# A change to a kernel

A Trainium2 kernel in raw Bass. Each change is traced through the code before it is run; then its result is given, and at the end why.

## The inputs

From the reference program:

~~~python
D_MODEL = 1024
BATCH = 1
SEQ = 128
DEPTH = 2
DEC_BATCH = 1
DEC_SEQ = 256
PAST_LEN = 128
GRID_W = 64
ROPE_BASE = 10000.0
NORM_EPS = 1e-6
N_EVEN = (DEPTH + 1) // 2
N_ODD = DEPTH // 2
D_HALF = D_MODEL // 2
A_HEAD = 64
A_HEADS = D_HALF // A_HEAD
A_DECAY_LORA = 64
A_ICLR_LORA = 64
A_GATE_LORA = 128
GN_EPS = 64e-5
CONV_W = 3
C_HEADS = 8
C_HD = D_MODEL // C_HEADS // 2
Q_BLOCK = 128
P_HEADS = 8
P_NKEYS = 128
P_EXPERTS = P_NKEYS * P_NKEYS
P_QDIM = 256
P_TOPK = 16
P_BLOCK = 128
EVEN_SPLITS = [D_HALF, D_HALF, D_HALF, A_DECAY_LORA, A_ICLR_LORA, A_GATE_LORA, D_HALF, D_HALF, D_HALF]
EVEN_IN = 3 * D_HALF + A_DECAY_LORA + A_ICLR_LORA + A_GATE_LORA + 3 * D_HALF
ODD_IN = 3 * D_MODEL
kernel_name = "hybrid_rwkv7_shortconv_diffattn_peer_dit_step"
~~~

The reference program's inputs, by name, type and shape:

~~~text
x_prompt: float32 [1, 128, 1024]
x_sample: float32 [1, 256, 1024]
c: float32 [1, 1024]
state_rwkv: float32 [1, 1, 2, 8, 64, 64]
cache_k: float32 [1, 1, 128, 8, 2, 64]
cache_v: float32 [1, 1, 128, 8, 128]
c_ctx: float32 [1024]
w_ada: float32 [2, 1024, 6144]
b_ada: float32 [2, 6144]
norm_mix: float32 [2, 1024]
norm_ffn: float32 [2, 1024]
w_in_even: float32 [1, 1024, 3328]
rwkv_w0: float32 [1, 2, 512]
rwkv_w_up: float32 [1, 2, 64, 512]
rwkv_a0: float32 [1, 2, 512]
rwkv_a_up: float32 [1, 2, 64, 512]
rwkv_g_up: float32 [1, 128, 512]
rwkv_k_k: float32 [1, 512]
rwkv_k_a: float32 [1, 512]
rwkv_r_k: float32 [1, 8, 64]
rwkv_ln_g: float32 [1, 512]
rwkv_ln_b: float32 [1, 512]
conv_w: float32 [1, 3, 512]
w_out_even: float32 [1, 1024, 1024]
w_in_odd: float32 [1, 1024, 3072]
diff_lam: float32 [1, 4, 64]
diff_subln: float32 [1, 128]
w_out_odd: float32 [1, 1024, 1024]
peer_w_q: float32 [2, 1024, 2048]
peer_sub_keys: float32 [2, 8, 2, 128, 128]
peer_u: float32 [2, 16384, 1024]
peer_v: float32 [2, 16384, 1024]
final_norm: float32 [1024]
~~~

## The kernel

This version passes the check below. Parts that the changes do not touch are left out, as marked.

~~~python
import math
from contextlib import ExitStack
# ... lines 3 to 8 stand in the diff
AX_X = mybir.AxisListType.X
P = 128
D = 1024
DC = D // P
NT = 3
T = NT * P
COND = [0, 1, 1]
# ... lines 16 to 22 stand in the diff
GBLK = 16
NBLK = T // GBLK
GJ = 8
NORM_EPS = 1e-6
GN_EPS = 64e-5
LAM_INIT = 0.8 - 0.6 * math.exp(-0.3)
N_MIX_IN = [26, 24]
LAYER_TILES = [48 + n + 8 + 16 + 2 * NJ for n in N_MIX_IN]
# ... lines 31 to 44 left out
def stage_tiles(layer):
    at = sum(LAYER_TILES[:layer])
    out = {}
    for name, n in (("ada", 48), ("mix_in", N_MIX_IN[layer]), ("mix_out", 8), ("query", 16), ("peer", 2 * NJ)):
# ... lines 49 to 54 stand in the diff
    shape[axis] = n
    return a.broadcast_to(shape)
def build(nc, A):
# ... lines 58 to 68 stand in the diff
        silu_c = sb("silu_c", [P, DC, 2])
        mods = sb("mods", [P, 48, 2])
        mod_scale = sb("mod_scale", [P, 2, DC, 2])
# ... lines 72 to 78 stand in the diff
            return const[:, CONST[name], :]
        def ft(name, i=0, n=1):
            return feats[:, FEAT[name] + i:FEAT[name] + i + n]
        def area(at, *dims):
            n = 1
            for d_ in dims:
                n *= d_
            ap = arena[:, at:at + n]
            if len(dims) == 2:
                ap = ap.rearrange("p (a b) -> p a b", a=dims[0])
            elif len(dims) == 3:
                ap = ap.rearrange("p (a b c) -> p a b c", a=dims[0], b=dims[1])
# ... lines 91 to 97 stand in the diff
        dirv = [area(9984 + d * 6144, 4, NF, T) for d in range(2)]
        KAP, BET, GAM, RHO = range(4)
# ... lines 100 to 119 left out
        lora = hTf[:, 0:1024].rearrange("p (d n) -> p d n", d=2)
        gup = hTf[:, 1024:1536]
        scan_mask = hTf[:, 1536:1536 + T]
        sfin = hTf[:, 2048:2560].rearrange("p (d f v) -> p d f v", d=2, f=NF)
# ... lines 124 to 129 stand in the diff
        cv = area(10240, D)
        orow = area(11264, NT, D)
        yT_odd = area(14336, DC, T)
# ... lines 133 to 142 left out
        acts = area(0, LAG, T)
        qT = area(12288, 16, T)
        skT = area(18432, 16, P)
        selp = area(12288, 2, 1024)
# ... lines 147 to 156 stand in the diff
        tv = area(SM + 768, NH, TOPK)
        ti = area(SM + 896, NH, TOPK).bitcast(U32)
        tab = area(SM + 1024, 2, 128).bitcast(U32)
        tabf = area(SM + 1280, 2, 128)
        sel3 = area(SM + 1536, 3, 128)
        gsum = area(SM + 1920, 2, 8)
        fin_g = area(20480, D)
# ... lines 164 to 169 stand in the diff
        cond_sig = sem("cond_sig")
        silu_ready = sem("silu_ready")
        mods_ready = sem("mods_ready")
        x_updated = sem("x_updated")
# ... lines 174 to 176 left out
        hT_by_act = sem("hT_by_act")
        hT_by_dve = sem("hT_by_dve")
# ... lines 179 to 225 left out
        keys_in = sem("keys_in")
# ... lines 227 to 238 left out
        g_in = [sem(f"g_in{i}") for i in range(2)]
        gelu_done = sem("gelu_done")
        ga_ready = sem("ga_ready")
# ... lines 242 to 249 left out
        def _(sp):
            sp.dma_start(feats[:, :], A["feats"]).then_inc(params_in, 16)
            sp.dma_start(const[:, :, :], A["const"]).then_inc(params_in, 16)
# ... lines 253 to 297 stand in the diff
                g = g0 + k
                pe.wait_ge(landed[g % RING], 16 * (g // RING + 1) + it * 16)
                return ring[:, g % RING, :].rearrange("p (c n) -> p c n", c=DC)
            def ada(layer):
                if layer == 0:
                    pe.wait_ge(silu_ready, 1)
                for n in range(48):
                    w = tile_landed(stage_tiles(layer)["ada"], n)
                    for c in range(DC):
# ... lines 307 to 312 stand in the diff
                for t in range(NT):
                    pe.wait_ge(xn_ready, NT * n + t + 1)
                    for hf in range(2):
                        for c in range(4):
                            mm = pe.transpose(ps[:, 2 * t + hf, c * P:(c + 1) * P],
                                              xn[:, t, (4 * hf + c) * P:(4 * hf + c + 1) * P], ident)
                        mm.then_inc(xT_ready, 1)
                pe.wait_ge(hT_by_act, NT * (n + 1))
# ... lines 321 to 332 stand in the diff
                        g = g0 + nb * 4 + q
                        pe.wait_ge(landed[g % RING], 16 * (g // RING + 1))
                        w = ring[:, g % RING, :].rearrange("p (c n) -> p c n", c=2)
                        for cc in range(2):
                            c = 2 * q + cc
                            for t in range(NT):
                                mm = pe.matmul(ps[:, 3 * nb + t, :], act[:, c, t * P:(t + 1) * P], w[:, cc, :],
                                               start=(c == 0), stop=(c == DC - 1))
                        mm.then_inc(multiplied, 1)
# ... lines 342 to 369 left out
            def rwkv_units():
# ... lines 371 to 379 left out
                for q, (d, t) in enumerate(UNITS):
                    ts = slice(t * P, (t + 1) * P)
# ... lines 382 to 397 left out
                    base = n[0]
# ... lines 399 to 526 left out
            def peer(layer):
                at = stage_tiles(layer)["peer"]
                pe.wait_ge(keys_in, 16 * (layer + 1))
                pe.wait_ge(gate_taken, 8 * (layer + 1))
                for t in range(NT):
                    for b in range(4):
# ... lines 533 to 536 left out
                        for c in range(4):
                            hj = 4 * b + c
                            mm = pe.matmul(ps[:, b, c * P:(c + 1) * P], qT[:, hj, t * P:(t + 1) * P], skT[:, hj, :],
# ... lines 540 to 551 stand in the diff
                        u_tile((at + 8 * t, k), k, 0, U0 + 8 * t, 0, first=(layer == 0 and t == 0 and k < 2))
                    if t == NT:
                        break
# ... lines 555 to 569 left out
                    gate_groups(G0, G0 == 0)
# ... lines 571 to 609 stand in the diff
                at = stage_tiles(layer)
                if layer:
                    pe.wait_ge(x_updated, 12)
# ... lines 613 to 620 left out
                    pe.wait_ge(y_even_ready, 1)
# ... lines 622 to 628 stand in the diff
                row_project(at["mix_out"], mix_y(layer))
                norm_T(2 * layer + 1)
                project(at["query"], 16, proj_base(layer))
                gate_rows(2 * layer + 1)
                peer(layer)
        @block.scalar
        def _(act):
            order = [0]
            def chained(ins):
# ... lines 638 to 643 stand in the diff
                        act.wait_ge(x_in, 32)
                    else:
                        act.wait_ge(x_updated, 6 * (n - 1) + 3 + t + 1)
                    col = NT * n + t
                    chained(act.activation(xn[:, t, :], x[:, t, :], ACT.Square, accum_out=norm_ss[:, col:col + 1]))
                    act.activation(norm_std[:, col:col + 1], norm_ss[:, col:col + 1], ACT.Sqrt, scale=1.0 / D,
                                   bias=ft("eps", 0)).then_inc(std_ready, 1)
            def norm_evac(n):
# ... lines 652 to 654 left out
                    act.wait_ge(outs_done, 32)
# ... lines 656 to 668 stand in the diff
                act.activation(proj[0:HD, WA, :], proj[0:HD, WA, :], ACT.Tanh).then_inc(lora_act, 1)
                act.activation(proj[:, GD, :], proj[:, GD, :], ACT.Sigmoid).then_inc(lora_act, 1)
                for m in range(20):
# ... lines 672 to 678 left out
                    else:
                        act.activation(gT[:, f, :], ps[:, m % 4, 0:T], ACT.Copy).then_inc(lora_taken, 1)
# ... lines 681 to 683 left out
                for d in range(2):
                    act.wait_ge(q_ready, d + 1)
                    dv = dirv[d]
                    for dst, src, sg in (((RHO, qs, -1.0), (KAP, ql, -1.0), (GAM, qs, 1.0)) if d == 0 else
                                         ((RHO, ql, 1.0), (KAP, qs, 1.0), (GAM, ql, -1.0))):
                        act.activation(dv[:, dst], src, ACT.Exp, scale=sg).then_inc(exp_ready, 1)
# ... lines 690 to 694 left out
            def attention():
                for n in range(6):
                    act.wait_ge(multiplied, stage_tiles(1)["mix_in"] + 16 + 4 * (n // 3) + 4)
                    act.activation(vrow[:, n % 3, 512 * (n // 3):512 * (n // 3) + 512], ps[:, n, :], ACT.Copy).then_inc(v_taken, 1)
                for hf in range(2):
                    act.wait_ge(krow_ps, hf + 1)
                    act.activation(krow[:, hf * 512:(hf + 1) * 512], ps[:, 6 + hf, :], ACT.Copy).then_inc(krow_ready, 1)
# ... lines 702 to 712 left out
                for n in range(24):
# ... lines 714 to 718 left out
                    nb = 1 if n < NH else NT
                    act.activation(pT[:, n % 2, 0:nb, :], ps[:, 4 + n % 2, 0:nb * P].rearrange("p (a b) -> p a b", a=nb),
                                   ACT.Copy).then_inc(pT_taken, 1)
                act.wait_ge(on_sums, 1)
                act.activation(oss, oss, ACT.Sqrt, scale=1.0 / P, bias=ft("eps", 0)).then_inc(on_root, 1)
                for b in range(6):
                    act.wait_ge(oT_ready, b + 1)
                    for c in range(4):
                        ins = act.activation(yT_odd[:, 4 * (b % 2) + c, (b // 2) * P:(b // 2 + 1) * P],
                                             ps[:, b, c * P:(c + 1) * P], ACT.Copy, scale=lamc[:, 3:4])
                    ins.then_inc(y_odd_ready, 1)
            def peer(layer):
                at = stage_tiles(layer)["peer"]
# ... lines 732 to 748 stand in the diff
                    act.wait_ge(gexp_in, NT * layer + t + 1)
# ... lines 750 to 770 left out
                load_g(0, 0)
                load_g(1, 1)
                with act.Fori(0, (NJ - LAG) // LAG) as r:
                    with act.Fori(0, 2) as i2:
# ... lines 775 to 788 stand in the diff
                at = stage_tiles(layer)
# ... lines 790 to 804 left out
        def _(dve):
            order = [0]
            def chained(ins):
                order[0] += 1
                ins.then_inc(dve_order, 1)
                dve.wait_ge(dve_order, order[0])
            def tt(out, a, b, op):
                return dve.tensor_tensor(out, a, b, op)
            def modulation(layer):
                dve.wait_ge(multiplied, stage_tiles(layer)["ada"] + 48)
                if layer:
                    dve.wait_ge(x_updated, 12)
# ... lines 817 to 837 left out
            def norm_evac(n):
# ... lines 839 to 841 left out
                    dve.wait_ge(outs_done, 32)
# ... lines 843 to 852 stand in the diff
                for q in range(4):
# ... lines 854 to 861 left out
            def residual(n, bank, ready):
                dve.wait_ge(gate_taken, 4 * (n + 1))
                for nb in range(2):
                    dve.wait_ge(multiplied, ready[nb])
                    for t in range(NT):
                        cols = slice(512 * nb, 512 * nb + 512)
                        tmp = upd[:, (NT * nb + t) % 2, :]
                        if NT * nb + t >= 2:
# ... lines 870 to 875 stand in the diff
                chained(tt(z, z, y, ALU.mult))
# ... lines 877 to 879 left out
                for w, lo in ((0, 1), (8, 0)):
                    for f in range(NF):
                        for a, b in ((0, P), (P, T)):
                            out = y[:, f, a + 1:b] if lo else y[:, f, a:b - 1]
                            src = z[:, f, a:b - 1] if lo else z[:, f, a + 1:b]
# ... lines 885 to 933 left out
            def rwkv_units():
# ... lines 935 to 943 left out
                for q, (d, t) in enumerate(UNITS):
# ... lines 945 to 947 left out
                    for hf in range(2):
# ... lines 949 to 951 left out
                        tt(mat[:, hf, XTM], bc(ident, 1, 4), mat[:, hf, XTM], ALU.subtract).then_inc(fill_taken, 1)
                    for hf in range(2):
                        b = four(filled())
                        chained(tt(mat[:, hf, XM], b, bc(lvl[:, d, 0, :], 1, 4), ALU.mult))
                        tt(mat[:, hf, XM], bc(ident, 1, 4), mat[:, hf, XM], ALU.subtract).then_inc(fill_taken, 1)
# ... lines 957 to 959 left out
                    for lv in range(1, LEVELS):
                        for hf in range(2):
                            tt(mat[:, hf, PM], four(filled()), bc(lvl[:, d, lv, :], 1, 4), ALU.mult).then_inc(fill_taken, 1)
                        for which in ((XM, XTM) if lv < LEVELS - 1 else (XTM,)):
                            for hf in range(2):
                                tt(mat[:, hf, which], mat[:, hf, which], four(filled()), ALU.subtract).then_inc(fill_taken, 1)
# ... lines 966 to 1006 left out
            def attention():
# ... lines 1008 to 1057 left out
                chained(dve.reciprocal(oss, oss))
                for t in range(NT):
# ... lines 1060 to 1066 stand in the diff
                        ins = dve.max(sv[:, hj, lo], s[:, hj, :])
                    chained(ins)
                    for hj in range(16):
                        ins = dve.max_index(si[:, hj, lo], sv[:, hj, lo], s[:, hj, :])
# ... lines 1071 to 1078 left out
                for r in range(2):
                    lo = slice(8 * r, 8 * r + 8)
# ... lines 1081 to 1090 left out
                tt(tv, tv, bc(gsum[:, 1, :], 2, TOPK), ALU.subtract).then_inc(gexp_in, 1)
# ... lines 1092 to 1096 left out
                for w in range(2):
                    for hh in range(2):
# ... lines 1099 to 1102 left out
                        src = bc(sif4[:, 4 * hh:4 * hh + 4, w, :], 2, TOPK)
# ... lines 1104 to 1110 left out
                dve.tensor_copy(selT, ps[:, 4, 0:3 * P].rearrange("p (w t) -> p w t", w=3)).then_inc(selT_taken, 1)
# ... lines 1112 to 1127 left out
            def peer(layer):
                dve.wait_ge(scores_taken, 12 * (layer + 1))
                for t in range(NT):
                    rank(layer, t)
                    spread(layer, t)
# ... lines 1133 to 1159 stand in the diff
            for layer in range(2):
                at = stage_tiles(layer)
# ... lines 1162 to 1167 stand in the diff
                    rwkv_units()
                    group_norm()
                else:
                    attention()
                gate_rows(2 * layer)
                mo = at["mix_out"]
# ... lines 1174 to 1179 stand in the diff
                residual(2 * layer + 1, lambda nb, t: 2 * t + nb, (end, end))
# ... lines 1181 to 1186 stand in the diff
            pool.dma_start(scan_mask, A["scan_mask"]).then_inc(lora_in, 16)
            pool.wait_ge(prep_done, 1)
            pool.dma_start(s0, A["state"]).then_inc(state_in, 16)
            for d in range(2):
                pool.wait_ge(state_ready, d + 1)
# ... lines 1192 to 1197 stand in the diff
            pool.dma_start(ropec, A["rope"]).then_inc(caches_in, 16)
            pool.dma_start(lamv, A["diff_lam"].partition_broadcast(P)).then_inc(caches_in, 16)
            pool.wait_ge(krow_ready, 2)
            pool.dma_start(A["out_k"], krow).then_inc(outs_done, 16)
            pool.wait_ge(v_taken, 6)
            pool.dma_start(A["out_v"], vrow[:, 0, :]).then_inc(outs_done, 16)
# ... lines 1204 to 1209 stand in the diff
            pool.dma_start(A["y_prompt"], xn[:, 0, :]).then_inc(outs_done, 16)
            pool.wait_ge(xn_ready, NT * 4 + 3)
            pool.dma_start(A["y_sample"].rearrange("(t p) d -> p t d", p=P), xn[:, 1:3, :]).then_inc(outs_done, 16)
            pool.wait_ge(outs_done, 96)
def kernel(**inputs):
# ... lines 1215 to 1220 left out
    def stationary(w):
        n = w.shape[1] // P
        return w.reshape(DC, P, n, P).transpose(2, 1, 0, 3).reshape(n, P, D)
    def moving(w):
        return w.reshape(4, 2, P, 2, 512).transpose(3, 0, 2, 1, 4).reshape(8, P, D)
    arr = {}
    cond = np.stack([z["c_ctx"], z["c"][0]])
    b_ada = z["b_ada"].reshape(2, 48, P).transpose(2, 0, 1).reshape(P, 96)
    feats = [cols(z["rwkv_w0"]), cols(z["rwkv_a0"]), cols(z["rwkv_k_k"]), cols(z["rwkv_k_a"]), cols(z["rwkv_r_k"]),
             cols(z["rwkv_ln_g"]), cols(z["rwkv_ln_b"]), cols(z["conv_w"]), cols(z["norm_mix"]), cols(z["norm_ffn"]),
             b_ada, cond.reshape(2, DC, P).transpose(2, 1, 0).reshape(P, 16), cols(z["diff_subln"]),
             np.tile(np.array([[NORM_EPS, GN_EPS]], np.float32), (P, 1))]
# ... lines 1233 to 1238 left out
    for base in (0, HD):
# ... lines 1240 to 1243 left out
    consts = {"ident": eye, "ones": np.ones((P, P), np.float32),
              "head_ones": (a[:, None] // HD == a[None, :] // HD).astype(np.float32),
              "iota": np.tile(a.astype(np.float32), (P, 1)), "rot": rot, "upper": up, "lower": up.T,
# ... lines 1247 to 1249 left out
    for lv in range(LEVELS):
        b = 1 << lv
        off = ((a[:, None] // (2 * b) == a[None, :] // (2 * b)) & (a[:, None] // b > a[None, :] // b)).astype(np.float32)
# ... lines 1253 to 1259 left out
    cs = np.stack([np.cos(ang), np.sin(ang)]).transpose(2, 0, 1)
# ... lines 1261 to 1274 left out
    for layer in range(2):
        arr[f"ada{layer}"] = stationary(z["w_ada"][layer])
        arr[f"query{layer}"] = stationary(z["peer_w_q"][layer])
        arr[f"mix_out{layer}"] = moving(z["w_out_even" if layer == 0 else "w_out_odd"][0])
        arr[f"u{layer}"] = z["peer_u"][layer].reshape(P, NJ, DC, P).transpose(1, 3, 2, 0).reshape(NJ, P, D)
# ... lines 1280 to 1286 stand in the diff
    for k, v in arr.items():
        A[k] = nc.dram_tensor(f"in_{k}", v.shape, mybir.dt.from_np(v.dtype), kind="ExternalInput").ap()
    outs = {"y_prompt": (P, D), "y_sample": (2 * P, D), "out_state": (2, P, NF, HD), "out_k": (P, D), "out_v": (P, D)}
    for k, shape in outs.items():
        A[k] = nc.dram_tensor(k, shape, F32, kind="ExternalOutput").ap()
# ... lines 1292 to 1297 left out
~~~

## The check

Each version is built for the chip and then run in the instruction-level simulator with its race detector on. The run must end, and the outputs must be finite and agree with the reference within bounds. A version can fail by a data race, a semaphore race, a deadlock, NaN or inf, wrong values, a read of memory that it has not written, or a refusal by the build. The simulator fills memory that was never written with NaN and refuses most reads of bytes that still belong to an earlier tile.

## Change 1, to the kernel above

~~~diff
--- before.py
+++ after.py
@@ -3,6 +3,7 @@
 import concourse.bass as bass
 from concourse import mybir
 F32 = mybir.dt.float32
+F32R = mybir.dt.float32r
 U32 = mybir.dt.uint32
 ALU = mybir.AluOpType
 ACT = mybir.ActivationFunctionType
@@ -16,7 +17,8 @@
 NH = 8
 HD = 64
 NF = 4
-RING = 8
+RING = 4
+UNROLL = 8
 LAG = 32
 NJ = 128
 TOPK = 16
@@ -49,6 +51,18 @@
         out[name] = at
         at += n
     return out
+def tile_kinds():
+    kinds = []
+    for n in N_MIX_IN:
+        kinds += ["d"] * 48 + (["p"] * 26 if n == 26 else ["p"] * 16 + ["d"] * 8) + ["d"] * 8 + ["p"] * 16
+        kinds += ["u"] * LAG + ["u", "v"] * (NJ - LAG) + ["v"] * LAG
+    seen, out = {k: 0 for k in "dpuv"}, []
+    for k in kinds:
+        out.append((k, seen[k]))
+        seen[k] += 1
+    return out
+TILES = tile_kinds()
+SPLITS_BEFORE = [sum(k != "d" for k, _ in TILES[:g]) for g in range(len(TILES) + 1)]
 def bc(ap, axis, n):
     a = ap.unsqueeze(axis)
     shape = list(a.shape)
@@ -58,11 +72,12 @@
     with ExitStack() as ctx:
         def sb(name, shape, dt=F32):
             return ctx.enter_context(nc.sbuf_tensor(name, shape, dt))
+        def sb_at(name, shape, base, at, dt=F32R):
+            return nc.alloc_sbuf_tensor_at(name, shape, dt, offset=base + 4 * at)
         def sem(name):
             return ctx.enter_context(nc.semaphore(name))
         ps = ctx.enter_context(nc.psum_tensor("ps", [P, 8, 512], F32))
         x = sb("x", [P, NT, D])
-        hT = sb("hT", [P, DC, T])
         ring = sb("ring", [P, RING, D])
         const = sb("const", [P, N_CONST, P])
         feats = sb("feats", [P, N_FEAT])
@@ -72,7 +87,13 @@
         gate_bc = sb("gate_bc", [P, 2, D])
         xn = sb("xn", [P, NT, D])
         stat = sb("stat", [P, 96])
-        arena = sb("arena", [P, 32000])
+        hbase = nc.sbuf_base
+        hslab = sb("hslab", [P, 2 * DC * T])
+        abase = nc.sbuf_base
+        arena = sb("arena", [P, 33024])
+        assert hbase % 32 == 0 and abase - hbase == 8 * DC * T and nc.sbuf_base - abase == 4 * 33024
+        hT_hi = sb_at("hT_hi", [P, DC, T], hbase, 0)
+        hT_lo = sb_at("hT_lo", [P, DC, T], hbase, DC * T)
         g_dram = nc.dram_tensor("g_dram", [NBLK, P, P, GBLK], F32).ap()
         ident, ones, head_ones, iota, rot = (const[:, CONST[n], :] for n in ("ident", "ones", "head_ones", "iota", "rot"))
         def cm(name):
@@ -91,7 +112,7 @@
             elif len(dims) == 4:
                 ap = ap.rearrange("p (a b c d) -> p a b c d", a=dims[0], b=dims[1], c=dims[2])
             return ap
-        hTf = hT[:, :, :].rearrange("p c t -> p (c t)")
+        hTf = hslab
         proj = area(0, 26, T)
         R_, K_, V_, WA, GD, BG, CG, HC = 0, 4, 8, 12, 13, 14, 18, 22
         YT_EVEN = 10
@@ -124,6 +145,7 @@
         upd = area(0, 2, 512)
         nil = stat[:, 90:91]
         s0 = xn[:, :, :].rearrange("p a b -> p (a b)")[:, 0:512].rearrange("p (d f v) -> p d f v", d=2, f=NF)
+        hT32 = area(16384, DC, T)
         qk = area(0, 16, T)
         vrow = area(6144, NT, D)
         ckT = area(9216, 8, P)
@@ -147,10 +169,14 @@
         onehot = area(12288 + 2048, 2, 2, 4, P)
         gstage = area(12288 + 4096, 2, P, GBLK)
         gtile = area(12288, 2, NBLK, GJ * GBLK)
-        sc = area(20480, NT, 16, P)
-        ga = area(26624, 4, T)
-        selT = area(28160, 3, P)
-        SM = 29312
+        sc = [area(20480, 16, P), area(22528, 16, P), area(24 * T, 16, P)]
+        selT = area(24576, 3, P)
+        SM = 24960
+        w_hi = sb_at("w_hi", [P, 2, D], abase, 26896)
+        w_lo = sb_at("w_lo", [P, 2, D], abase, 26896 + 2 * D)
+        ga_hi = sb_at("ga_hi", [P, 2, T], abase, 30992)
+        ga_lo = sb_at("ga_lo", [P, 2, T], abase, 30992 + 2 * T)
+        ga = xn[:, :, :].rearrange("p a b -> p (a b)")[:, 2048:2048 + 2 * T].rearrange("p (k t) -> p k t", k=2)
         sv = area(SM, 16, TOPK)
         si = area(SM + 256, 16, TOPK).bitcast(U32)
         sif = area(SM + 512, 16, TOPK)
@@ -164,6 +190,11 @@
         cand = xn[:, :, :].rearrange("p a b -> p (a b)")[:, 0:2048].rearrange("p (h c) -> p h c", h=NH)
         landed = [sem(f"weight_landed{i}") for i in range(RING)]
         multiplied = sem("multiplied")
+        hi_ready = sem("hi_ready")
+        lo_ready = {k: sem(f"lo_ready_{k}") for k in "puv"}
+        h32_ready = sem("h32_ready")
+        ga_f32 = sem("ga_f32")
+        ga_high = sem("ga_high")
         params_in = sem("params_in")
         x_in = sem("x_in")
         state_in = sem("state_in")
@@ -253,45 +284,64 @@
             sp.dma_start(x[:, 0, :], A["x_prompt"]).then_inc(x_in, 16)
             sp.dma_start(x[:, 1:3, :], A["x_sample"].rearrange("(t p) d -> p t d", p=P)).then_inc(x_in, 16)
             sp.dma_start(lvl, A["levels"]).then_inc(params_in, 16)
-            def load_tile(src, g0, k, it):
-                g = g0 + k
-                slot = g % RING
-                if g >= RING or not isinstance(it, int):
-                    sp.wait_ge(multiplied, (g - RING + 1) + it * RING)
-                sp.dma_start(ring[:, slot, :], src).then_inc(landed[slot], 16)
+            def slot_free(g, it=None, step=0, turns=0):
+                if it is None:
+                    if g < RING:
+                        return
+                    kind, n = TILES[g - RING]
+                    sp.wait_ge(multiplied if kind == "d" else lo_ready[kind], (g - RING if kind == "d" else n) + 1)
+                    return
+                kind, n1 = TILES[g + step - RING]
+                value = [g + i * step - RING if kind == "d" else TILES[g + i * step - RING][1] for i in range(1, turns)]
+                inc = value[1] - value[0] if turns > 2 else 0
+                assert all(TILES[g + i * step - RING][0] == kind for i in range(1, turns))
+                assert value == [value[0] + i * inc for i in range(turns - 1)]
+                sp.wait_ge(multiplied if kind == "d" else lo_ready[kind], it * inc + (value[0] - inc + 1))
+            def stream(g0, turns, parts):
+                step = len(parts)
+                def turn(i):
+                    for k, (src, at, inc) in enumerate(parts):
+                        g = g0 + k
+                        if isinstance(i, int):
+                            slot_free(g)
+                            tile = src[at]
+                        else:
+                            slot_free(g, i, step, turns)
+                            tile = src[bass.ds(i * inc + at, 1)].rearrange("a p n -> (a p) n")
+                        sp.dma_start(ring[:, g % RING, :], tile).then_inc(landed[g % RING], 16)
+                turn(0)
+                if turns > 1:
+                    with sp.Fori(1, turns) as i:
+                        turn(i)
             def load_all(src, g0, n):
-                loops = n // RING
-                rest = 0
-                if g0 < RING:
-                    for k in range(RING):
-                        load_tile(src[k], g0, k, 0)
-                    rest = RING
-                    loops -= 1
-                if loops > 0:
-                    with sp.Fori(0, loops) as i:
-                        for k in range(RING):
-                            load_tile(src[bass.ds(i * RING + rest + k, 1)].rearrange("a p n -> (a p) n"),
-                                      g0 + rest, k, i)
-                for n0 in range(rest + loops * RING, n):
-                    load_tile(src[n0], g0, n0, 0)
+                turns = n // RING
+                first = 0
+                for m in range(1, turns):
+                    if TILES[g0 + m * RING - RING][0] == TILES[g0 + m * RING - 1][0]:
+                        first = m
+                        break
+                for m in range(first):
+                    stream(g0 + m * RING, 1, [(src, m * RING + k, 0) for k in range(RING)])
+                stream(g0 + first * RING, turns - first, [(src, first * RING + k, RING) for k in range(RING)])
+                for k in range(turns * RING, n):
+                    stream(g0 + k, 1, [(src, k, 0)])
             for layer in range(2):
                 at = stage_tiles(layer)
                 load_all(A[f"ada{layer}"], at["ada"], 48)
-                load_all(A[f"mix_in{layer}"], at["mix_in"], N_MIX_IN[layer])
+                if layer == 0:
+                    load_all(A["mix_in0"], at["mix_in"], 26)
+                else:
+                    load_all(A["mix_in1"], at["mix_in"], 16)
+                    load_all(A["mix_v1"], at["mix_in"] + 16, 8)
                 load_all(A[f"mix_out{layer}"], at["mix_out"], 8)
                 load_all(A[f"query{layer}"], at["query"], 16)
                 g0 = at["peer"]
                 u, v = A[f"u{layer}"], A[f"v{layer}"]
                 load_all(u, g0, LAG)
                 g0 += LAG
-                with sp.Fori(0, (NJ - LAG) // 4) as i:
-                    for k in range(4):
-                        load_tile(u[bass.ds(i * 4 + LAG + k, 1)].rearrange("a p n -> (a p) n"), g0, 2 * k, i)
-                        load_tile(v[bass.ds(i * 4 + k, 1)].rearrange("a p n -> (a p) n"), g0, 2 * k + 1, i)
+                stream(g0, (NJ - LAG) // 4, [p for k in range(4) for p in ((u, LAG + k, 4), (v, k, 4))])
                 g0 += 2 * (NJ - LAG)
-                with sp.Fori(0, LAG // RING) as i:
-                    for k in range(RING):
-                        load_tile(v[bass.ds(i * RING + NJ - LAG + k, 1)].rearrange("a p n -> (a p) n"), g0, k, i)
+                load_all(v[NJ - LAG:NJ], g0, LAG)
         @block.tensor
         def _(pe):
             def tile_landed(g0, k, it=0):
@@ -307,6 +357,19 @@
                         mm = pe.matmul(ps[:, 7, 2 * n:2 * n + 2], w[:, c, :], silu_c[:, c, :],
                                        start=(c == 0), stop=(c == DC - 1))
                     mm.then_inc(multiplied, 1)
+            def split_landed(g0, k, it=0, step=0):
+                g = g0 + k
+                kind, n = TILES[g]
+                inc = sum(x == kind for x, _ in TILES[g:g + step]) if step else 0
+                pe.wait_ge(lo_ready[kind], (n + 1) + it * inc)
+                return w_hi[:, g % 2, :], w_lo[:, g % 2, :]
+            def by_hT(out, w):
+                hi, lo = (x.rearrange("p (c n) -> p c n", c=DC) for x in w)
+                for c in range(DC):
+                    pe.matmul(out, hi[:, c, :], hT_hi[:, c, :], start=(c == 0), stop=False)
+                    pe.matmul(out, hi[:, c, :], hT_lo[:, c, :], start=False, stop=False)
+                    mm = pe.matmul(out, lo[:, c, :], hT_hi[:, c, :], start=False, stop=(c == DC - 1))
+                return mm
             def norm_T(n):
                 if n == 0:
                     pe.wait_ge(params_in, 16 * N_PARAM_LOADS)
@@ -321,12 +384,10 @@
                 pe.wait_ge(hT_by_dve, NT * (n + 1))
             def project(g0, count, base):
                 for n in range(count):
-                    w = tile_landed(g0, n)
+                    w = split_landed(g0, n)
                     if n >= 4:
                         pe.wait_ge(proj_taken, base + n - 3)
-                    for c in range(DC):
-                        mm = pe.matmul(ps[:, n % 4, 0:T], w[:, c, :], hT[:, c, :], start=(c == 0), stop=(c == DC - 1))
-                    mm.then_inc(multiplied, 1)
+                    by_hT(ps[:, n % 4, 0:T], w).then_inc(multiplied, 1)
             def row_project(g0, act, first_wait=None):
                 for nb in range(2):
                     for q in range(4):
@@ -540,12 +601,10 @@
                                            start=True, stop=True)
                         mm.then_inc(scores_ready, 1)
                 def u_tile(g0, k, it, n0, step, first=False):
-                    w = tile_landed(g0[0], g0[1], it)
+                    w = split_landed(g0[0], g0[1], it, 2 * step)
                     if not first:
                         pe.wait_ge(gelu_done, (n0 + k - 1) + it * step)
-                    for c in range(DC):
-                        mm = pe.matmul(ps[:, 6 + k % 2, 0:T], w[:, c, :], hT[:, c, :], start=(c == 0), stop=(c == DC - 1))
-                    mm.then_inc(multiplied, 1)
+                    by_hT(ps[:, 6 + k % 2, 0:T], w).then_inc(multiplied, 1)
                 U0 = NJ * layer
                 for t in range(NT + 1):
                     for k in range(8):
@@ -571,39 +630,35 @@
                     with pe.Fori(1, 16) as i:
                         gate_groups(i * 2 + G0, False)
                 pe.wait_ge(g_taken, 96 * (layer + 1))
-                def v_mms(g, k, start, stop):
+                def v_tile(g, n, it=0, step=0, first=False, last=False):
+                    hi, lo = split_landed(g, 0, it, UNROLL if step else 0)
+                    pe.wait_ge(ga_ready, (NJ * layer + n + 1) + it * step)
                     for t in range(NT):
                         for nb in range(2):
-                            mm = pe.matmul(ps[:, 2 * t + nb, :], ga[:, k % 4, t * P:(t + 1) * P],
-                                           ring[:, g % RING, nb * 512:(nb + 1) * 512], start=start, stop=stop,
-                                           skip_group_check=True)
+                            ts, cs = slice(t * P, (t + 1) * P), slice(nb * 512, (nb + 1) * 512)
+                            for q, (l_, r_) in enumerate(((ga_hi, hi), (ga_hi, lo), (ga_lo, hi))):
+                                mm = pe.matmul(ps[:, 2 * t + nb, :], l_[:, n % 2, ts], r_[:, cs],
+                                               start=(first and q == 0), stop=(last and q == 2), skip_group_check=True)
                     mm.then_inc(multiplied, 1)
-                def v_wait(g, n, it, step):
-                    pe.wait_ge(landed[g % RING], 16 * (g // RING + 1) + it * 16)
-                    pe.wait_ge(ga_ready, (NJ * layer + n + 1) + it * step)
                 g0 = at + LAG
                 STEADY = (NJ - LAG) // 4
                 for k in range(4):
                     u_tile((g0, 2 * k), k, 0, U0 + LAG, 0)
-                    v_wait(g0 + 2 * k + 1, k, 0, 0)
-                    v_mms(g0 + 2 * k + 1, k, k == 0, False)
+                    v_tile(g0 + 2 * k + 1, k, first=(k == 0))
                 g0 += 8
                 with pe.Fori(0, STEADY - 1) as i:
                     for k in range(4):
                         u_tile((g0, 2 * k), k, i, U0 + LAG + 4, 4)
-                        v_wait(g0 + 2 * k + 1, 4 + k, i, 4)
-                        v_mms(g0 + 2 * k + 1, k, False, False)
+                        v_tile(g0 + 2 * k + 1, 4 + k, i, 4)
                 g0 += 8 * (STEADY - 1)
                 n0 = NJ - LAG
-                with pe.Fori(0, LAG // RING - 1) as i:
-                    for k in range(RING):
-                        v_wait(g0 + k, n0 + k, i, RING)
-                        v_mms(g0 + k, k, False, False)
-                g0 += LAG - RING
-                n0 = NJ - RING
-                for k in range(RING):
-                    v_wait(g0 + k, n0 + k, 0, 0)
-                    v_mms(g0 + k, k, False, k == RING - 1)
+                with pe.Fori(0, LAG // UNROLL - 1) as i:
+                    for k in range(UNROLL):
+                        v_tile(g0 + k, n0 + k, i, UNROLL)
+                g0 += LAG - UNROLL
+                n0 = NJ - UNROLL
+                for k in range(UNROLL):
+                    v_tile(g0 + k, n0 + k, last=(k == UNROLL - 1))
             def proj_base(layer):
                 return 26 if layer == 0 else 26 + 16 + 16
             for layer in range(2):
@@ -622,7 +677,7 @@
                 else:
                     project(at["mix_in"], 16, 42)
                     pe.wait_ge(proj_taken, 42 + 16)
-                    row_project(at["mix_in"] + 16, hT)
+                    row_project(at["mix_in"] + 16, hT32)
                     attention()
                     pe.wait_ge(y_odd_ready, 6)
                 gate_rows(2 * layer)
@@ -638,6 +693,11 @@
                 order[0] += 1
                 ins.then_inc(act_order, 1)
                 act.wait_ge(act_order, order[0])
+            def high(g, it=0, step=0):
+                act.wait_ge(landed[g % RING], 16 * (g // RING + 1) + it * (16 * step // RING))
+                if SPLITS_BEFORE[g] >= 2:
+                    act.wait_ge(multiplied, (g - 1) + it * step)
+                act.activation(w_hi[:, g % 2, :], ring[:, g % RING, :], ACT.Copy).then_inc(hi_ready, 1)
             def norm_stats(n):
                 for t in range(NT):
                     if n == 0:
@@ -656,13 +716,19 @@
                 for t in range(NT):
                     act.wait_ge(xT_ready, 6 * n + 2 * t + 1)
                     for c in range(4):
-                        ins = act.activation(hT[:, c, t * P:(t + 1) * P], ps[:, 2 * t, c * P:(c + 1) * P], ACT.Identity,
+                        ins = act.activation(hT32[:, c, t * P:(t + 1) * P], ps[:, 2 * t, c * P:(c + 1) * P], ACT.Identity,
                                              bias=mods[:, 24 * w + c, COND[t]:COND[t] + 1],
                                              scale=mod_scale[:, w, c, COND[t]:COND[t] + 1])
-                    ins.then_inc(hT_by_act, 1)
+                    ins.then_inc(h32_ready, 1)
+                    act.wait_ge(h32_ready, NT * n + t + 1)
+                    act.activation(hT_hi[:, 0:4, t * P:(t + 1) * P], hT32[:, 0:4, t * P:(t + 1) * P], ACT.Copy).then_inc(hT_by_act, 1)
             def take_projection(g0, count, dst):
+                high(g0)
+                high(g0 + 1)
                 for n in range(count):
                     act.wait_ge(multiplied, g0 + n + 1)
+                    if n + 2 < count:
+                        high(g0 + n + 2)
                     act.activation(dst[:, n, :], ps[:, n % 4, 0:T], ACT.Copy).then_inc(proj_taken, 1)
             def rwkv_prep():
                 act.wait_ge(proj_taken, 26)
@@ -732,17 +798,24 @@
                 for t in range(NT):
                     for b in range(4):
                         act.wait_ge(scores_ready, 12 * layer + 4 * t + b + 1)
-                        act.activation(sc[:, t, 4 * b:4 * b + 4, :], ps[:, b, :].rearrange("p (a b) -> p a b", a=4),
+                        act.activation(sc[t][:, 4 * b:4 * b + 4, :], ps[:, b, :].rearrange("p (a b) -> p a b", a=4),
                                        ACT.Copy).then_inc(scores_taken, 1)
                 def store_block(b, blk):
                     act.dma_start(g_dram[bass.ds(blk, 1)].rearrange("a i j t -> (a i) (j t)"),
                                   gstage[:, b].rearrange("p j t -> p (j t)")).then_inc(g_stored[b], 16)
+                def high_in(g, r, i2):
+                    act.wait_ge(landed[g % RING], 16 * (g // RING + 1) + r * (16 * 64 // RING) + i2 * (16 * 32 // RING))
+                    act.wait_ge(multiplied, (g - 1) + r * 64 + i2 * 32)
+                    act.activation(w_hi[:, g % 2, :], ring[:, g % RING, :], ACT.Copy).then_inc(hi_ready, 1)
                 def load_g(m, b):
                     act.dma_start(gtile[:, b], g_dram[:, :, bass.ds(m * GJ, GJ), :].rearrange("b i j t -> i b (j t)"))\
                        .then_inc(g_in[b], 16)
+                high(at)
+                high(at + 1)
                 for t in range(NT + 1):
                     for k in range(8):
                         act.wait_ge(multiplied, at + 8 * t + k + 1)
+                        high(at + 8 * t + k + 2)
                         act.activation(acts[:, 8 * t + k, :], ps[:, 6 + k % 2, 0:T], ACT.Gelu).then_inc(gelu_done, 1)
                     if t == NT:
                         break
@@ -775,14 +848,19 @@
                         for b in range(2):
                             for k in range(8):
                                 j0 = 8 * b + k
+                                act.wait_ge(multiplied, (at + LAG + 2 * j0 + 1) + r * (2 * LAG) + i2 * 32)
+                                high_in(at + LAG + 2 * j0 + 2, r, i2)
                                 act.wait_ge(ga_ready, (NJ * layer + j0 + 1) + r * LAG + i2 * 16)
-                                act.wait_ge(multiplied, (at + LAG + 2 * j0 + 1) + r * (2 * LAG) + i2 * 32)
                                 act.activation(acts[:, bass.ds(i2 * 16 + j0, 1), :].rearrange("p a t -> p (a t)"),
                                                ps[:, 6 + k % 2, 0:T], ACT.Gelu).then_inc(gelu_done, 1)
+                                high_in(at + LAG + 2 * j0 + 3, r, i2)
                             load_g(r * 4 + i2 * 2 + (b + 2), b)
-                for b in range(2):
-                    act.wait_ge(ga_ready, NJ * layer + (NJ - LAG) + 8 * (b + 1))
-                    load_g(14 + b, b)
+                g0 = at + LAG + 2 * (NJ - LAG)
+                for k in range(LAG - 2):
+                    high(g0 + k + 2)
+                    if k in (8, 16):
+                        act.wait_ge(ga_ready, NJ * layer + (NJ - LAG) + k)
+                        load_g(13 + k // 8, k // 8 - 1)
             act.wait_ge(params_in, 16 * N_PARAM_LOADS)
             act.activation(silu_c[:, :, :], ft("cond", 0, 16).rearrange("p (c k) -> p c k", k=2), ACT.Sigmoid).then_inc(cond_sig, 1)
             for layer in range(2):
@@ -843,10 +921,15 @@
                 for t in range(NT):
                     dve.wait_ge(xT_ready, 6 * n + 2 * t + 2)
                     for c in range(4):
-                        ins = dve.tensor_scalar(hT[:, 4 + c, t * P:(t + 1) * P], ps[:, 2 * t + 1, c * P:(c + 1) * P],
+                        ins = dve.tensor_scalar(hT32[:, 4 + c, t * P:(t + 1) * P], ps[:, 2 * t + 1, c * P:(c + 1) * P],
                                                 mod_scale[:, w, 4 + c, COND[t]:COND[t] + 1],
                                                 mods[:, 24 * w + 4 + c, COND[t]:COND[t] + 1], ALU.mult, ALU.add)
-                    ins.then_inc(hT_by_dve, 1)
+                    chained(ins)
+                    ts = slice(t * P, (t + 1) * P)
+                    chained(dve.tensor_copy(hT_hi[:, 4:8, ts], hT32[:, 4:8, ts]))
+                    tt(hT_lo[:, 4:8, ts], hT32[:, 4:8, ts], hT_hi[:, 4:8, ts].bitcast(F32), ALU.subtract)
+                    dve.wait_ge(hT_by_act, NT * n + t + 1)
+                    tt(hT_lo[:, 0:4, ts], hT32[:, 0:4, ts], hT_hi[:, 0:4, ts].bitcast(F32), ALU.subtract).then_inc(hT_by_dve, 1)
             def gate_rows(n):
                 xf = xn[:, :, :].rearrange("p a b -> p (a b)")
                 w, layer = n % 2, n // 2
@@ -870,6 +953,10 @@
                             dve.wait_ge(x_updated, 6 * n + NT * nb + t - 1)
                         chained(tt(tmp, ps[:, bank(nb, t), :], gate_bc[:, COND[t], cols], ALU.mult))
                         tt(x[:, t, cols], x[:, t, cols], tmp, ALU.add).then_inc(x_updated, 1)
+            def low(g, it=0, inc=0, per=0):
+                dve.wait_ge(hi_ready, (SPLITS_BEFORE[g] + 1) + it * inc)
+                tt(w_lo[:, g % 2, :], ring[:, g % RING, :], w_hi[:, g % 2, :].bitcast(F32), ALU.subtract)\
+                    .then_inc(lo_ready[TILES[g][0]], 1)
             def short_conv():
                 dve.wait_ge(proj_taken, 26)
                 z, y = proj[:, CG:CG + NF, :], proj[:, HC:HC + NF, :]
@@ -1060,7 +1147,7 @@
                     o3 = orow[:, t, :].rearrange("p (h e) -> p h e", h=NH)
                     tt(o3, o3, bc(oss[:, NH * t:NH * t + NH], 2, P), ALU.mult).then_inc(on_ready, 1)
             def rank(layer, t):
-                s = sc[:, t]
+                s = sc[t]
                 for r in range(2):
                     lo = slice(8 * r, 8 * r + 8)
                     for hj in range(16):
@@ -1133,27 +1220,36 @@
                 dve.wait_ge(g_ready, 96 * (layer + 1))
                 dve.tensor_copy(nil, norm_std[:, 0:1]).then_inc(onehots_read, 1)
                 at = stage_tiles(layer)["peer"]
-                def gated(j0, i2, off, r):
-                    b, k = (j0 % 16) // 8, j0 % 8
+                def gated(j0, g, i2, r):
+                    b, k, js = (j0 % 16) // 8, j0 % 8, j0 % 32
+                    tr, ti = (64, 32) if r is not None else (0, 16)
+                    r = 0 if r is None else r
+                    n = NJ * layer + j0
+                    dve.wait_ge(hi_ready, (SPLITS_BEFORE[g] + 1) + r * tr + i2 * ti)
+                    tt(w_lo[:, g % 2, :], ring[:, g % RING, :], w_hi[:, g % 2, :].bitcast(F32), ALU.subtract)\
+                        .then_inc(lo_ready["v"], 1)
                     if k == 0:
-                        dve.wait_ge(g_in[b], 16 * (8 * layer + 1 + 2 * (j0 // 32)) + i2 * 16 + (r * 32 if r is not None else 0))
-                    js = j0 % 32
-                    if r is not None:
-                        dve.wait_ge(gelu_done, (NJ * layer + j0 + 1) + r * LAG + i2 * 16)
-                        dve.wait_ge(multiplied, off + r * (2 * LAG) + i2 * 32)
-                    else:
-                        dve.wait_ge(gelu_done, (NJ * layer + j0 + 1) + i2 * 16)
-                        dve.wait_ge(multiplied, off + i2 * 16)
-                    tt(ga[:, k % 4, :].rearrange("p (b t) -> p b t", t=GBLK),
+                        dve.wait_ge(g_in[b], 16 * (8 * layer + 1 + 2 * (j0 // 32)) + i2 * 16 + r * 32)
+                    dve.wait_ge(gelu_done, (n + 1) + r * LAG + i2 * 16)
+                    if layer or j0 >= 2:
+                        dve.wait_ge(ga_ready, (n - 1) + r * LAG + i2 * 16)
+                    tt(ga[:, k % 2, :].rearrange("p (b t) -> p b t", t=GBLK),
                        acts[:, bass.ds(i2 * 16 + js, 1), :].rearrange("p a (b t) -> p (a b) t", t=GBLK),
-                       gtile[:, b, :, GBLK * k:GBLK * (k + 1)], ALU.mult).then_inc(ga_ready, 1)
+                       gtile[:, b, :, GBLK * k:GBLK * (k + 1)], ALU.mult).then_inc(ga_f32, 1)
+                    dve.wait_ge(multiplied, (back_count(j0, g, ti)) + r * tr + i2 * ti)
+                    dve.wait_ge(ga_f32, (n + 1) + r * LAG + i2 * 16)
+                    dve.tensor_copy(ga_hi[:, k % 2, :], ga[:, k % 2, :]).then_inc(ga_high, 1)
+                    dve.wait_ge(ga_high, (n + 1) + r * LAG + i2 * 16)
+                    tt(ga_lo[:, k % 2, :], ga[:, k % 2, :], ga_hi[:, k % 2, :].bitcast(F32), ALU.subtract).then_inc(ga_ready, 1)
+                def back_count(j0, g, ti):
+                    return g - 3 if ti == 32 else g - 1
                 with dve.Fori(0, (NJ - LAG) // LAG) as r:
                     with dve.Fori(0, 2) as i2:
                         for j0 in range(16):
-                            gated(j0, i2, at + LAG + 2 * j0 - 6, r)
+                            gated(j0, at + LAG + 2 * j0 + 1, i2, r)
                 with dve.Fori(0, 2) as i2:
                     for j0 in range(16):
-                        gated(NJ - LAG + j0, i2, at + LAG + 2 * (NJ - LAG) + j0 - 3, None)
+                        gated(NJ - LAG + j0, at + LAG + 2 * (NJ - LAG) + j0, i2, None)
             dve.wait_ge(params_in, 16 * N_PARAM_LOADS)
             dve.wait_ge(cond_sig, 1)
             tt(silu_c[:, :, :], silu_c[:, :, :], ft("cond", 0, 16).rearrange("p (c k) -> p c k", k=2), ALU.mult).then_inc(silu_ready, 1)
@@ -1162,6 +1258,8 @@
                 normalise(2 * layer)
                 modulation(layer)
                 norm_evac(2 * layer)
+                for n in range([26, 16][layer]):
+                    low(at["mix_in"] + n)
                 if layer == 0:
                     short_conv()
                     rwkv_prep()
@@ -1174,6 +1272,8 @@
                 residual(2 * layer, lambda nb, t: 3 * nb + t, (mo + 4, mo + 8))
                 normalise(2 * layer + 1)
                 norm_evac(2 * layer + 1)
+                for n in range(16):
+                    low(at["query"] + n)
                 gate_rows(2 * layer + 1)
                 peer(layer)
                 end = at["peer"] + 2 * NJ
@@ -1181,6 +1281,15 @@
             normalise(4)
         @block.gpsimd
         def _(pool):
+            def u_low(layer):
+                g0 = stage_tiles(layer)["peer"]
+                for start, turns, stride in ((0, LAG // UNROLL, 1), (LAG, (NJ - LAG) // 4, 2)):
+                    with pool.Fori(0, turns) as i:
+                        for k in range(0, UNROLL, stride):
+                            g = g0 + start + k
+                            pool.wait_ge(hi_ready, (SPLITS_BEFORE[g] + 1) + i * UNROLL)
+                            pool.tensor_tensor(w_lo[:, g % 2, :], ring[:, g % RING, :], w_hi[:, g % 2, :].bitcast(F32),
+                                               ALU.subtract).then_inc(lo_ready["u"], 1)
             pool.wait_ge(multiplied, stage_tiles(0)["mix_in"] + 26)
             pool.dma_start(lora, A["lora"]).then_inc(lora_in, 16)
             pool.dma_start(gup, A["gup"]).then_inc(lora_in, 16)
@@ -1192,6 +1301,7 @@
                 pool.dma_start(A["out_state"][d], sfin[:, d]).then_inc(outs_done, 16)
             pool.wait_ge(x_updated, 6)
             pool.dma_start(skT, A["keys"][0]).then_inc(keys_in, 16)
+            u_low(0)
             pool.wait_ge(x_updated, 12)
             pool.dma_start(ckT, A["cache_kT"]).then_inc(caches_in, 16)
             pool.dma_start(cv, A["cache_v"]).then_inc(caches_in, 16)
@@ -1204,6 +1314,7 @@
             pool.wait_ge(outs_done, 64)
             pool.wait_ge(x_updated, 18)
             pool.dma_start(skT, A["keys"][1]).then_inc(keys_in, 16)
+            u_low(1)
             pool.wait_ge(x_updated, 19)
             pool.dma_start(fin_g, A["final_norm"].partition_broadcast(P)).then_inc(fin_in, 16)
             pool.wait_ge(xn_ready, NT * 4 + 1)
@@ -1280,7 +1391,7 @@
         arr[f"v{layer}"] = z["peer_v"][layer].reshape(P, NJ, D).transpose(1, 0, 2)
     arr["mix_in0"] = stationary(z["w_in_even"][0])
     wo = z["w_in_odd"][0]
-    arr["mix_in1"] = np.concatenate([stationary(wo[:, 0:2 * D]), moving(wo[:, 2 * D:])], axis=0)
+    arr["mix_in1"], arr["mix_v1"] = stationary(wo[:, 0:2 * D]), moving(wo[:, 2 * D:])
     arr = {k: np.ascontiguousarray(v) for k, v in arr.items()}
     nc = bacc.Bacc("TRN2", target_bir_lowering=False, num_devices=1)
     A = {}
~~~

### Trace

1. Hunks in order.
 - F32R is added, RING goes 8 to 4, and UNROLL is 8.
 - `tile_kinds`, `TILES` and `SPLITS_BEFORE` are added.
 - `hT` is replaced by `hslab` with aliases `hT_hi` and `hT_lo`; arena grows to 33024 words.
 - `hT32 = area(16384, DC, T)` is new. `sc`, `selT`, `SM`, `ga`, `w_hi`, `w_lo`, `ga_hi` and `ga_lo` are placed.
 - Semaphores `hi_ready`, `lo_ready`, `h32_ready`, `ga_f32` and `ga_high` are added.
 - The SP loader is rewritten with `slot_free` and `stream`.
 - PE gets `split_landed`, `by_hT` and `v_tile`; `row_project` of layer 1 reads `hT32`.
 - ACT gets `high`, and `norm_evac` writes `hT32` then `hT_hi`.
 - DVE `norm_evac` writes `hT32`, `hT_hi` and `hT_lo`; `low` and `gated` write the low parts.
 - Pool runs `u_low(0)` and `u_low(1)` after each `skT` load.
 - `mix_v1` becomes its own DRAM input.

2. Space. Before: `hT` 12288 B, ring 8 x 4096 = 32768 B, arena 128000 B, together 173056 B. After: `hslab` 24576 B, ring 16384 B, arena 132096 B, together 173056 B. Growth is zero. The aliases reuse those bytes: `hT_lo` ends at word 6144 of `hslab`, and `ga_lo` ends at 30992 + 1536 = 32528, below 33024.

3. Arena layout of the small buffers. `sc` covers 20480 to 22528, 22528 to 24576, and 9216 to 11264. `selT` covers 24576 to 24960. SM = 24960 and `gsum` ends at SM + 1936 = 26896, where `w_hi` begins. `w_lo` begins at 28944 and ends at 30992. `sc[2]` lies in acts rows 24 to 31. Those rows are written at t = 3, after the ranking that the visible `scores_taken` and spread chain feeds; part of that chain is left out, so nothing is concluded there.

4. Is the ring slot freed too early? For g = 52, TILES[48] is the first "p", n = 0, so SP waits `lo_ready["p"] >= 1`. The DVE `low` waits `hi_ready >= 1`, so both readers of slot 0 are finished. For g = 48, TILES[44] is "d", so the wait is `multiplied >= 45`. Both hold.

5. Is the `w_hi` slot reused under PE? `high(g)` waits `multiplied >= g - 1`, which is the completion of tile g - 2, the former holder of slot g % 2. `low(g)` follows `hi_ready`, so `w_lo` is covered too. The first split tile 48 has SPLITS_BEFORE 0 and needs no wait. In the u phase, k = 0 waits `multiplied >= at + 1`, then `high(at + 2)` needs at + 1. No cycle appears.

6. Steady phase. `high_in(at + LAG + 2*j0 + 3)` needs `multiplied >= at + LAG + 2*j0 + 2`, that is, v tile j0 done. That tile needs `ga_ready` j0 + 1, which needs gelu j0, issued earlier on ACT. `gated` needs `multiplied >= g - 3` with g = at + LAG + 2*j0 + 1. That is tile g - 4, v tile j0 - 2, the earlier holder of `ga_hi` slot j0 % 2. In the tail `back_count` gives g - 1, tile g - 2, with the same meaning. The seam j0 = 96 waits g - 1, and tile g - 2 is v tile 94, so it closes.

7. Are the products legal? `by_hT` and `v_tile` use the same dtype on both operands and three products, hi*hi, hi*lo and lo*hi. Pool `tensor_tensor` touches only SBUF, so the rule against PSUM on GpSimd is respected. The output of 384 or 512 fp32 columns fits one bank.

8. Who else owns the bytes of `hT32`? It spans 16384 to 16384 + 8*384 = 19456. Neighbours in the arena include `dirv` (9984 to 22272), `yT_odd` (14336 to 17408), `qT` (12288 to 18432), `gtile` (12288 to 18432) and `skT = area(18432, 16, P)` (18432 to 20480). The overlap with `skT` is words 18432 to 19456. Chunk 5 of `hT32` starts at 16384 + 1920 = 18304 and chunk 8 would start at 19456. The shared words are therefore most of chunk 5 and all of chunks 6 and 7, which DVE writes.

9. When is each written? `pool.wait_ge(x_updated, 6)` is followed by `pool.dma_start(skT, A["keys"][0]).then_inc(keys_in, 16)`. The sixth `x_updated` is the end of `residual(0, ...)`. Straight after it DVE runs `normalise(1)` and `norm_evac(1)`, whose line is `ins = dve.tensor_scalar(hT32[:, 4 + c, t * P:(t + 1) * P], ...)`. Three times, for t = 0, 1, 2, it writes chunks 4 to 7, then reads them for `hT_hi` and `hT_lo`.

10. Does a wait order the two? The DVE side waits `xT_ready >= 6 + 2t + 2`, raised by PE after transposes of `xn`, then `hT_by_act`. Neither comes from the key DMA. The `outs_done >= 32` wait in `norm_evac` counts the state outputs, which Pool issues before the key load; it says nothing of `keys_in`. The printed consumer of `keys_in` is PE in `peer`, `pe.wait_ge(keys_in, 16 * (layer + 1))`, long after `norm_evac`. In the other direction Pool waits only for `x_updated`, which precedes the `hT32` writes. The DMA and the DVE writes and reads are unordered both ways. The Trainium skill's DMA page says a completion semaphore is what shows that the data has landed, and none is waited on here.

11. Was the clash present before? The old `hT` was its own tensor, outside the arena, so the key load met only dead `dirv` bytes. Layer 1 repeats the fault: `x_updated >= 18` precedes `keys[1]`, and `norm_evac(3)` writes `hT32`.

12. Does layer 1's mix use add another? `row_project(at["mix_in"] + 16, hT32)` reads `hT32` before attention; `cv` (10240 to 11264) and `ckT` (9216 to 10240) lie below 16384, and `yT_odd` is written after `oT_ready`. These close. The `qT` overlap also closes: `qT` is evacuated after projections that waited `hT_by_dve`, whose last increment follows every DVE read of `hT32`.

13. Weighing. The ring, slot and gating counts hold. The `skT` load against `hT32` has no ordering on any schedule, and the race detector should meet it at `norm_evac(1)`, before any output is compared. If the keys landed late they would spoil `hT32`; if they landed early, `hT32` would spoil the keys. The forecast is a data race.

Verdict before the run: it fails with a data race (chance of passing: 4 in 100).

### Result

The version failed with a data race.

~~~text
RaceCondition: Single-core race (core 0)
WRITE(arena) without proper synchronization with prior op WRITE(arena) that updates keys_in to 16, but this WRITE only waited on keys_in >= 0. The prior op is SDMA packets on SWDGE queue 0 (qPoolDynamic) engines 0,1,2,3,4,5,6,7,8,9,10,11,12,13,14,15 (#6 on engine 0).
Prior Instruction I-18736 :  PL DMACopy wait:S[x_updated]>=6 out=[dt.float32@arena_set+18432:[[33024, 128], [1, 2048]]] in=[dt.float32@in_keys_set:[[2048, 128], [1, 2048]]] queue=qPoolDynamic mode=Copy oob_is_err=True cce_op=AluOpType.bypass single_packet=False ant_dge_precooked=False  update:S[keys_in]+=16
Current Instruction I-13842 : DVE TensorScalarPtr out=[dt.float32@arena_set+18688:[[33024, 128], [1, 128]]] in=[dt.float32@ps_set+768:[[4096, 128], [1, 128]], dt.float32@mod_scale_set+28:[[32, 128], [1, 1]], dt.float32@mods_set+60:[[96, 128], [1, 1]]] op0=AluOpType.mult reverse0=False op1=AluOpType.add reverse1=False apply_transpose=False is_tensor_scalar_addr=False is_scalar_tensor_tensor=False is_tensor_tensor_scan=False negate_second_output=False 
~~~

## Trying a fix

Steps 8 to 11 found this fault. The prior op is the load of `keys[0]` at arena word 18432 behind `x_updated` 6; I-13842 writes `hT32` chunk 6 at 18688. Each key load must also wait for `hT_by_dve`, 6 in layer 0 and 12 in layer 1, which follows all reads of `hT32`.

~~~diff
--- before.py
+++ after.py
@@ -1301,4 +1301,5 @@
                 pool.dma_start(A["out_state"][d], sfin[:, d]).then_inc(outs_done, 16)
             pool.wait_ge(x_updated, 6)
+            pool.wait_ge(hT_by_dve, NT * 2)
             pool.dma_start(skT, A["keys"][0]).then_inc(keys_in, 16)
             u_low(0)
@@ -1314,4 +1315,5 @@
             pool.wait_ge(outs_done, 64)
             pool.wait_ge(x_updated, 18)
+            pool.wait_ge(hT_by_dve, NT * 4)
             pool.dma_start(skT, A["keys"][1]).then_inc(keys_in, 16)
             u_low(1)
~~~

The last `hT_by_dve` of each `norm_evac` follows the last DVE use of `hT32`, and `project` reads only `hT_hi` and `hT_lo`, so the keys may then land. No printed step before `hT_by_dve` 6 or 12 needs the new loads, so no cycle is expected. The main risk is a second clash in layer 1: attention buffers and `ropec`, whose places are left out, may share words 16384 to 19456 with `hT32`. Chance of passing: 60 in 100.

The patched version passed the check.

The run bears out that waiting for `hT_by_dve` orders the key loads after the uses of `hT32`; it does not show that this is the only wait that would do. The patched version was not run on a chip. The patch cures the fault and gives up the overlap of each load with the normalisation, the transposes and `norm_evac` that follow the residual; the kept `x_updated` waits are now redundant. The same run raised no layer 1 clash, which the forecast feared from left-out lines. The layer 1 hunk was not tested alone. No other place for `hT32` is shown to be free.

## Why change 1 failed

The deciding rule, stated by the message, is that overlapping writes by a DMA and by an engine need a wait that orders them. The Trainium skill's DMA page gives the other half: only the full completion count shows that a DMA's data has landed.

Before the change, `hT` was a tensor of its own, so the early release by `x_updated` was enough for the key load.

A chip could be harmed: either the activations or the keys could be overwritten, by timing (not run).

The trace in hindsight. Steps 8 to 10 decided it, and the result confirms them.

Step 6 has one false claim: "tile g - 2 is v tile 94". For j0 = 96, g = at + LAG + 192, so tile g - 2 is u tile 127 and v tile 94 is tile g - 3. The wait for g - 1 covers both, so the slot is still safe. Step 5 is too general where it calls tile g - 2 the former holder: for the first two tiles of layer 1's `mix_in` and of each `query` stage, tile g - 2 is a "d" tile that uses no `w_hi` slot, and the former holder is earlier. The wait covers it all the same.

The layer 1 repeat in step 11 is in the code and the patch's second hunk removes it; the message shows only layer 0. In step 10 the condition of the `outs_done` wait stands in left-out lines. Step 3 left the `sc[2]` chain open for the same reason; the patched version settles it only for the simulator.

To carry over. When a buffer moves from its own tensor into a shared arena, list every other view of those words and check that the first write through each view, by a DMA or by an engine, is ordered after the last use of the view that held the words before it. A release that came late enough before may now come too early.
